# A change to a kernel

A Trainium2 kernel in raw Bass. Each change is traced through the code before it is run; then its result is given, and at the end why.

## The inputs

From the reference program:

~~~python
D_MODEL = 1024
BATCH = 1
SEQ = 256
DEPTH = 2
CTX_LEN = 256
GRID_W = 64
EPS = 1e-6
BR_WIDTH = D_MODEL // 2
N_BRANCH = 3
DA_SUB = 64
DA_VDIM = 2 * DA_SUB
DA_HEADS = BR_WIDTH // DA_VDIM
DA_QK = DA_HEADS * 2 * DA_SUB
BLOCK_Q = 128
ROPE_BASE = 10000.0
ROPE_NF = DA_SUB // 4
HY_WIDTH = BR_WIDTH
HY_SHORT = 3
HY_BANDS = 16
HY_EMB = 1 + 2 * HY_BANDS
HY_HIDDEN = 64
HY_TARGET = 1e-2
HY_FAST_DECAY = 0.3
HY_SLOW_DECAY = 1.5
HY_MIN_DECAY = math.log(HY_TARGET) / HY_SLOW_DECAY
HY_MAX_DECAY = math.log(HY_TARGET) / HY_FAST_DECAY
GM_WIDTH = BR_WIDTH
GM_GROUPS = 8
GM_CHUNK = 128
COL_K = 0
COL_V = COL_K + DA_QK
COL_Q = COL_V + BR_WIDTH
COL_GA = COL_Q + DA_QK
COL_HY = COL_GA + BR_WIDTH
COL_GB = COL_HY + 3 * HY_WIDTH
COL_GM = COL_GB + BR_WIDTH
COL_GC = COL_GM + 2 * GM_WIDTH
COL_MG = COL_GC + BR_WIDTH
COL_END = COL_MG + N_BRANCH * D_MODEL
DEPTH_2 = 1
HEAD_DIM = 64
ROPE_DIM = HEAD_DIM // 4
ROPE_THETA = 500000.0
NORM_EPS = 1e-6
ATTN_SCALE = HEAD_DIM ** -0.5
def setup_inputs(seed=0):
    out = dict(first_inputs(seed))
    for name, value in second_inputs(seed + 1).items():
        if name != "x":
            out[name + "_2"] = value
    return out
def setup_inputs(seed=0):
    import zlib
    import numpy as np
    out = dict(_drawn_inputs(seed))
    spreads = {}
    factors = {'ada_b': 2.77,
     'da_lambda': 6.628,
     'da_subln': 5.5,
     'hy_short_b': 3.892,
     'gm_ln_g': 8.0,
     'gm_ln_b': 8.0,
     'gm_bs': 3.044,
     'nsa_q_gain_2': 6.534,
     'nsa_kc_gain_2': 8.0,
     'nsa_ks_gain_2': 8.0,
     'nsa_kw_gain_2': 8.0,
     'nsa_pe_k_2': 8.0,
     'nsa_pe_v_2': 3.997,
     'moba_q_gain_2': 6.482,
     'moba_k_gain_2': 7.4,
     'g_ple_2': 3.849}
    for name, (base, spread) in spreads.items():
        noise = np.random.default_rng([zlib.crc32(name.encode()), seed]).standard_normal(out[name].shape)
        drawn = base * np.exp(spread * noise) if base else spread * noise
        out[name] = __import__('jax').numpy.asarray(drawn.astype(out[name].dtype))
    for name, factor in factors.items():
        out[name] = (out[name] * factor).astype(out[name].dtype)
    return out
~~~

## The kernel

This version passes the check below. Parts that the changes do not touch are left out, as marked.

~~~python
import math
import numpy as np
import concourse.bass as bass
from concourse import mybir
F32 = mybir.dt.float32
F32R = mybir.dt.float32r
I32 = mybir.dt.int32
ACT = mybir.ActivationFunctionType
ALU = mybir.AluOpType
AXX = mybir.AxisListType.X
P = 128
D = 1024
KT = D // P
# ... lines 14 to 18 left out
DEPTH = 2
# ... lines 20 to 26 left out
LN_FILL = [[3, 3, 3, 3], [3, 3]]
EARLY_SEL = 10
KEPT_SEL = 6
CROSS_SUMS = (18, 20, 22, 24, 25, 27, 29, 31)
CROSS_SQ = ((0, 1, 2, 3, 4), (5,), (6, 7), ())
# ... lines 32 to 38 stand in the diff
ROPE = ((0, 3), (3, 6), (6, 8))
D_FF = 2816
FT = D_FF // P
NCMP = 15
NEG = -1e30
# ... lines 44 to 48 left out
CONST_A = [("ident", P, P), ("mean_all", P, P), ("eps", P, 1), ("zero", P, 1), ("ones", P, 1), ("mean_col", P, 15 + P),
           ("ada_b0", P, 24), ("ada_b1", P, 24), ("norm_pre0", P, 8), ("norm_pre1", P, 8), ("norm_post0", P, 8), ("norm_post1", P, 8),
           ("subln0", P, 1), ("subln1", P, 1), ("lambda", P, 512)]
CONST_B = [("hy_z", 33, TOK)] + [(f"hy_{n}{l}", r, c) for l in range(DEPTH) for n, r, c in
# ... lines 53 to 75 left out
def plan():
# ... lines 77 to 102 left out
    for l in range(DEPTH):
# ... lines 104 to 186 left out
class Kernel:
# ... lines 188 to 191 left out
    def __init__(self, nc, ins, out):
        self.nc, self.ins, self.out = nc, ins, out
# ... lines 194 to 199 left out
        M, G = self.M, self.G
# ... lines 201 to 205 left out
    def mark(self, sem, *key):
        self.count[sem] = self.count.get(sem, 0) + 1
        if self.dry:
            assert key not in self.table, key
            self.table[key] = (sem, self.count[sem])
            return None, 1
        assert self.table[key] == (sem, self.count[sem]), key
        return self.sems[sem], 1
    def at(self, *key):
        if self.dry:
            return None, 0
        sem, value = self.table[key]
        return self.sems[sem], value
    def landing(self, name):
        if self.dry:
            assert name not in self.table
            self.table[name] = 16
            return None, 16
        return self.sems["in_" + name], 16
    def landed(self, name):
        if self.dry:
            return None, 0
        return self.sems["in_" + name], self.table[name]
# ... lines 229 to 235 left out
    def raw_landed(self, t):
# ... lines 237 to 240 left out
        return self.sems[f"raw{t % RAW}"], 16 * ((t - FRONT) // RAW + 1)
# ... lines 242 to 248 left out
    def memory(self):
        nc, sb = self.nc, self.sb
        self.G = [nc.alloc_psum_tensor(f"gemm_bank{i}", [P, 512], F32) for i in range(4)]
        self.M = [nc.alloc_psum_tensor(f"misc_bank{i}", [P, 512], F32) for i in range(4)]
# ... lines 253 to 256 left out
        at = nc.sbuf_base
# ... lines 258 to 260 left out
        at = nc.sbuf_base
        self.arena = sb("arena", [P, 24, ALL])
        self.arena_r = nc.alloc_sbuf_tensor_at("arena_r", [P, 24, ALL], F32R, offset=at)
        at = nc.sbuf_base
        self.y = sb("y", [P, 12, ALL])
        self.y_r = nc.alloc_sbuf_tensor_at("y_r", [P, 12, ALL], F32R, offset=at)
        self.tmp = sb("tmp", [P, 5, ALL])
        self.shared = sb("shared", [P, 2048])
        self.stat = sb("stat", [P, 40])
        self.sq_sum = sb("sq_sum", [P, ALL])
# ... lines 271 to 276 left out
        self.lam_e = [sb(f"lam_e{l}", [P, 4]) for l in range(DEPTH)]
# ... lines 278 to 285 left out
        self.const_a = sb("const_a", [P, sum(c for _, _, c in CONST_A)])
# ... lines 287 to 356 left out
    def pe_feature_joined(self, T, bank, hi, lo, begun=None):
        s = 1 if T.kind in ("ffg", "ffu") else 0
        for k in range(KT):
# ... lines 360 to 363 left out
            m = self.pe.matmul(bank[:, 0:TOK], lo[:, c], self.hi(k, s), start=False, stop=(k == KT - 1))
# ... lines 365 to 390 left out
    def pe_feature(self, T, bank, hi, lo, begun=None, col=0):
        if T.kind == "wout":
            h_hi, h_lo = ([half[:, k, 0:T.n] for k in range(KT)] for half in (self.mh, self.ml))
        elif T.l:
            h_hi, h_lo = ([half(k, 0) for k in range(KT)] for half in (self.hi, self.lo))
        else:
            h_hi, h_lo = ([half[:, k, 0:T.n] for k in range(KT)] for half in (self.hhi, self.hlo))
        for i in range(KT):
# ... lines 399 to 403 left out
            m = self.three(bank[:, 0:T.n], hi[:, c], lo[:, c], h_hi[k], h_lo[k], i == 0, i == KT - 1)
        return m
    def pe_tiles(self, n):
        for _ in range(n):
            self.pe_tile(self.tiles[self.pe_next])
            self.pe_next += 1
    def pe_tile(self, T):
# ... lines 411 to 418 left out
        if kind == "ada":
# ... lines 420 to 422 left out
            raw, bank = self.raw_tile(T.t), self.ada_bank(T)
# ... lines 424 to 428 left out
            for kk in range(2):
                c = 32 * ((2 * q + kk) % 4)
                m = pe.matmul(bank[c:c + 32, :], self.cond_w[:, 2 * q + kk, :], raw[:, kk * BR:(kk + 1) * BR], start=(q < 2), stop=(q >= 2), tile_position=(0, c))
# ... lines 432 to 523 left out
        return self.M[2] if (T.l, T.j[0]) in ASIDE else self.G[T.use % 4]
# ... lines 525 to 530 left out
    def pe_sum(self, stage, k, n, first=None, last=None):
# ... lines 532 to 535 left out
        first, last = k == 0 if first is None else first, k == KT - 1 if last is None else last
        self.pe.wait_ge(*self.at("sq", stage, k))
        self.pe.matmul(self.sum_bank.get(stage, self.M[0])[:, 0:n], self.c["mean_all"], self.tmp[:, k % 2, 0:n], start=first, stop=last).then_inc(*self.mark("pe_sum", "summed", stage, k))
    def pe_pooled(self, stage, n):
        bank = self.sum_bank.get(stage, self.M[0])[:, 0:n]
        self.pe.wait_ge(*self.at("pooled", stage, KT - 2))
# ... lines 542 to 557 stand in the diff
        pe, c = self.pe, self.c
        hid = self.hid(l)
        if s:
            pe.wait_ge(*self.at("hid", l, 0))
        pe.matmul(self.M[1][0:64, 0:TOK], c[f"hy_w{s + 1}{l}"], hid if s else c["hy_z"], start=True, stop=True).then_inc(*self.mark("pe_filter", "hid_mm", l, s))
    def pe_taps(self, l):
        pe, hid = self.pe, self.hid(l)
        pe.wait_ge(*self.at("hid", l, 1))
        pe.wait_ge(*self.landed(f"hy_w3{l}"))
        for part in range(2):
            for t in range(2):
                if l == 0 and part and t:
                    pe.wait_ge(*self.at("root", "x0", 1))
                pe.matmul(self.tap_bank(l, 2 * part + t)[:, :], hid[:, t::2], self.hy_w3[:, part * BR:(part + 1) * BR], start=True, stop=True).then_inc(*self.mark("pe_filter", "taps_mm", l, 2 * part + t))
    def tap_bank(self, l, i):
        return self.M[i if l else (i + 1) % 4]
    def tap_rows(self, l):
        b = 16 if l else 0
        return self.arena[:, b:b + 4, :], self.arena[:, b + 4:b + 8, :], self.y[:, 0:4, :] if l else self.arena[:, 8:12, :]
    def pe_tap_norm(self, l):
        pe, sq = self.pe, self.tap_rows(l)[1][:, 0, :]
        pe.wait_ge(*self.at("tap_add", l))
        for i in range(BT):
            m = pe.matmul(self.M[l][:, i:i + 1], sq[:, i * P:(i + 1) * P], self.c["ones"], start=True, stop=True)
# ... lines 582 to 586 left out
    def pe_spec(self, l):
# ... lines 588 to 590 left out
        pe.wait_ge(*self.landed("dft"))
# ... lines 592 to 595 left out
                pe.matmul(self.spec_bank(l, 2 * part + par)[:, :], self.dft[:, par, part * P:(part + 1) * P], sd[:, 2 * part + par, :], start=True, stop=True).then_inc(*self.mark("pe_filter", "spec_mm", l, 2 * part + par))
    def pe_front(self):
        pe = self.pe
        pe.wait_ge(*self.landed("const_h"))
        self.pe_hidden(0, 0)
# ... lines 601 to 610 stand in the diff
        tiles = self.tiles[FRONT:FRONT + 4]
        for step, (i, k) in enumerate(QUAD):
            T = tiles[i]
            s, c = T.t % SPLIT, slice(k * P, (k + 1) * P)
            if k == 0:
# ... lines 616 to 623 left out
            if step in QUAD_ADA:
                self.pe_tiles(2)
            elif step == QUAD_HIDDEN:
                self.pe_hidden(0, 1)
            elif step in QUAD_TURN:
                self.pe_turn(*ASIDE[QUAD_TURN.index(step)])
        assert self.pe_next == FRONT
# ... lines 631 to 633 left out
    def half(self, s):
        return slice(s * TOK, (s + 1) * TOK)
    def pe_cross_sum(self, s, k):
        self.pe.wait_ge(*self.at("sq", ("res", 0, s), k))
        self.pe.matmul(self.M[0][:, self.half(s)], self.c["mean_all"], self.tmp[:, k % 2, self.half(s)], start=(k == 0), stop=(k == KT - 1)).then_inc(*self.mark("pe_sum", "summed", ("res", 0, s), k))
# ... lines 639 to 663 left out
    def pe_cross_step(self, T, k, side):
        w, s = slice(k * P, (k + 1) * P), T.t % SPLIT
        return self.three(self.G[T.use % 4][:, self.half(side)], self.whi[:, s, w], self.wlo[:, s, w], self.hi(k, side), self.lo(k, side), k == 0, k == KT - 1)
# ... lines 667 to 674 left out
    def pe_first(self):
# ... lines 676 to 682 left out
        self.pe.wait_ge(*self.landed("const_b"))
# ... lines 684 to 759 left out
    def pe_conv(self, l):
        pe, seqs = self.pe, 1 if l else 2
        hy, ut, freq = self.arena[:, 0:12, :], self.arena[:, 12:16, :], self.freq
        self.pe_tiles(1)
        pe.wait_ge(*self.at("head_out", l, 3))
        pe.wait_ge(*self.landed("idft"))
# ... lines 766 to 790 left out
    def pe_gmlp(self, l):
        pe, ntt = self.pe, 2 if l else 4
        vt = self.arena[:, 20:24, :]
        for t in range(ntt):
# ... lines 795 to 798 left out
            if t == 0:
                pe.wait_ge(*self.landed(f"gm_ws{l}"))
                pe.wait_ge(*self.at("conv_y", l, 0 if l else 1, BT - 1))
            for j in range(BT):
                for g in range(2):
                    half = slice(g * 64, g * 64 + 64)
# ... lines 805 to 910 left out
    def pe_pair_values(self, p):
        i, j = divmod(p, 4)
        pe, mm, bank, n = self.pe, self.pe.matmul, self.pair_banks[p % 2][0], i + 1
# ... lines 914 to 930 left out
    def pe_block2(self):
        pe, mm = self.pe, self.pe.matmul
        b = self.M[1]
        pe.wait_ge(*self.landed("head_spread"))
        pe.wait_ge(*self.landed("ck_w2"))
        pe.wait_ge(*self.landed("cv_w2"))
# ... lines 937 to 1018 left out
    def tensor_program(self):
# ... lines 1020 to 1022 left out
        for l in range(DEPTH):
# ... lines 1024 to 1026 left out
    def act_sq(self, stage, k, n, src):
        if k >= 2:
            self.act.wait_ge(*(self.at("pooled", stage, max(1, k - 2)) if stage in POOLED else self.at("summed", stage, k - 2)))
        return self.act.activation(self.tmp[:, k % 2, 0:n], src, ACT.Square)
    def act_root(self, stage, n):
        self.act.wait_ge(*self.at("summed", stage, KT - 1))
        self.act.activation(self.tmp[:, 2, 0:n], self.sum_bank.get(stage, self.M[0])[:, 0:n], ACT.Sqrt, bias=self.c["eps"]).then_inc(*self.mark("act_root", "root", stage))
    def act_hi(self):
        t, act = self.act_next, self.act
        if t < len(self.tiles) and self.tiles[t].kind != "ada":
            act.wait_ge(*self.raw_landed(t))
            if t >= FRONT + SPLIT:
# ... lines 1039 to 1041 left out
    def act_tiles(self, n, split=True):
        for _ in range(n):
            if split:
                self.act_hi()
            self.act_tile(self.tiles[self.act_done])
            self.act_done += 1
    def act_tile(self, T):
        act, kind, l, j, n = self.act, T.kind, T.l, T.j, T.n
        b = self.G[T.use % 4]
        if kind == "ada":
            g, q = j
            if q == 3:
                act.wait_ge(*self.at("used", T.t))
                if (l, g) == self.LATE_ADA[0]:
                    act.wait_ge(*self.at("lam_sum", DEPTH - 1))
                elif T.t >= FRONT:
# ... lines 1058 to 1085 left out
        elif kind == "hy":
            act.wait_ge(*self.at("used", T.t))
            act.activation(self.arena[:, j, 0:n], b[:, 0:n], ACT.Identity, bias=self.sw[l][:, j, 3:4], scale=self.sw[l][:, j, 1:2]).then_inc(*self.mark("act_hy", "hy_mid", l, j))
# ... lines 1089 to 1111 left out
        elif kind == "wout":
            act.wait_ge(*self.at("used", T.t))
            act.wait_ge(*self.at("mod_gate", l))
            self.act_sq(("out", l), j, n, b[:, 0:n]).then_inc(*self.mark("act_sq", "sq", ("out", l), j))
# ... lines 1116 to 1119 left out
        elif kind == "head":
# ... lines 1121 to 1124 left out
            act.activation(self.tmp[:, 0, (j % 2) * TOK:(j % 2 + 1) * TOK], b[:, 0:TOK], ACT.Square).then_inc(*self.mark("act_evac", "evac", T.use))
# ... lines 1126 to 1138 left out
        elif kind == "wout2":
            if j >= 2:
                act.wait_ge(*self.at("pooled", "g_ffn", max(1, j - 2)))
            act.wait_ge(*self.at("evac", T.use))
            act.activation(self.tmp[:, j % 2, 0:TOK], self.x[:, j, 0:TOK], ACT.Square).then_inc(*self.mark("act_sq", "sq", "g_ffn", j))
# ... lines 1144 to 1168 left out
    def kept(self, k):
        return self.arena[:, k if k < KT else k + 8, TOK:ALL]
    def act_hidden(self, l, s):
        self.act.wait_ge(*self.at("hid_arg", l, s))
        self.act.activation(self.hid(l), self.tmp[0:64, 3, TOK:ALL], ACT.Sin).then_inc(*self.mark("act_filter", "hid", l, s))
    def act_tap_sq(self, l):
        act, (taps, sq, _) = self.act, self.tap_rows(l)
        act.wait_ge(*self.at("taps", l))
        for n in range(4):
            act.activation(sq[:, n, :], taps[:, n, :], ACT.Square).then_inc(*self.mark("act_filter", "tap_sq", l, n))
# ... lines 1179 to 1186 left out
    def act_front(self):
        act = self.act
        act.wait_ge(*self.landed("const_a"))
        act.activation(self.stat[:, 38:39], self.c["eps"], ACT.Sqrt, bias=self.c["zero"])
        act.wait_ge(*self.at("cond_silu"))
# ... lines 1192 to 1206 stand in the diff
        self.act_tiles(1, split=False)
        self.act_tiles(3)
        self.act_tap_sq(0)
        self.act_tiles(2)
        self.act_tap_root(0)
# ... lines 1212 to 1215 left out
        self.act.wait_ge(*self.landed("const_b"))
    def act_exps(self, l, u):
        nkeys, c = self.units(l)[u][0][2], 10 * (u % 2)
        self.act.wait_ge(*self.at("maxima", l, u))
        for m in range(2):
            self.act.activation(self.tmp[:, m, 0:nkeys], self.M[m][:, 0:nkeys], ACT.Exp, bias=self.stat[:, c + 2 + m:c + 3 + m], scale=0.125, accum_out=self.stat[:, c + 4 + m:c + 5 + m]).then_inc(*self.mark("act_exp", "exp", l, u, m))
    def act_attention(self, l):
# ... lines 1223 to 1226 left out
        for u in range(n):
# ... lines 1228 to 1239 left out
            elif u % 2:
                self.act_tiles(1, split=False)
# ... lines 1242 to 1247 left out
        for h in range(HEADS):
            act.activation(self.tmp[:, (0, 1, 3, 4)[h], 0:nt], self.y[:, h, 0:nt], ACT.Square).then_inc(*self.mark("act_att", "head_sq", l, h))
# ... lines 1250 to 1252 left out
    def act_conv(self, l):
        act, seqs = self.act, 1 if l else 2
        self.act_tiles(2)
        for i in range(2 * seqs):
            act.wait_ge(*self.at("u_turned", l, i))
            act.activation(self.arena[:, 12 + i, :], self.M[i][:, :], ACT.Copy).then_inc(*self.mark("act_conv", "ut", l, i))
        self.act_tiles(1)
        for c in range(BT):
            act.activation(self.y[:, 4 + c, 0:seqs * TOK], self.arena[:, 4 + c, 0:seqs * TOK], ACT.Identity, bias=self.c["zero"], scale=self.c[f"hy_bias{l}"][:, c:c + 1]).then_inc(*self.mark("act_conv", "biased", l, c))
        for s in range(seqs):
            for part in range(2):
                act.wait_ge(*self.at("fwd", l, s, part, 1))
                if s:
                    act.wait_ge(*self.at("split", l, s - 1, part))
# ... lines 1267 to 1272 left out
    def act_gmlp(self, l):
# ... lines 1274 to 1279 left out
        for t in range(ntt - 1):
            self.act_tiles(LN_FILL[l][t])
        if l == 0:
            self.act_tiles(1, split=False)
        self.act_tiles(LN_FILL[l][-1] - (l == 0))
# ... lines 1285 to 1296 stand in the diff
            t = self.tmp[:, (0, 1, 3, 4)[k % 4], :]
# ... lines 1298 to 1303 stand in the diff
        act.wait_ge(*self.at("mod" if k >= KT // 2 else "mod_begun", 0))
        if k >= 4:
            act.wait_ge(*self.at("h", 0, k - 4))
        for s in range(2):
            c = slice(s * TOK, (s + 1) * TOK)
            m = act.activation(t[:, c], self.arena[:, 12 + k, c], ACT.Identity, scale=self.modA[:, k, s:s + 1], bias=self.mods[0][:, k, s:s + 1])
# ... lines 1310 to 1314 left out
    def act_cross_sq(self, s, k):
        self.act.wait_ge(*self.at("x_new", 0, s, k))
        if k >= 2:
            self.act.wait_ge(*self.at("summed", ("res", 0, s), k - 2))
        self.act.activation(self.tmp[:, k % 2, self.half(s)], self.x[:, k, self.half(s)], ACT.Square).then_inc(*self.mark("act_sq", "sq", ("res", 0, s), k))
    def act_cross_root(self, stage, s):
        self.act.activation(self.tmp[:, 2, self.half(s)], self.M[0][:, self.half(s)], ACT.Sqrt, bias=self.c["eps"]).then_inc(*self.mark("act_root", "root", stage, s))
    def act_cross_h(self, s):
        for k in range(KT):
            self.act.wait_ge(*self.at("h_sum", 1, s, k))
            self.act.activation(self.hi(k, s), self.tmp[:, (0, 1, 3, 4)[k % 4], self.half(s)], ACT.Identity, bias=self.mods[1][:, k, s:s + 1]).then_inc(*self.mark("act_half", "h_hi", 1, s, k))
    def act_cross(self):
        act = self.act
        act.wait_ge(*self.at("summed", ("out", 0), KT - 1))
# ... lines 1329 to 1336 left out
        act.wait_ge(*self.at("summed", ("res", 0, 0), KT - 1))
# ... lines 1338 to 1344 left out
        act.wait_ge(*self.at("summed", ("res", 0, 1), KT - 1))
        self.act_cross_root(("res", 0), 1)
        self.act_cross_h(1)
    def act_block1(self, l):
        act, n = self.act, TOK if l else ALL
        if l:
            self.act_tiles(1, split=False)
# ... lines 1352 to 1371 left out
        for o in range(KT):
# ... lines 1373 to 1375 left out
            if l == 0 and o in (1, 3):
                self.act_hidden(1, o // 2)
# ... lines 1378 to 1383 left out
        for k in range(KT):
            act.wait_ge(*self.at("x_new", l, k))
            self.act_sq(("res", l), k, n, self.x[:, k, 0:n]).then_inc(*self.mark("act_sq", "sq", ("res", l), k))
# ... lines 1387 to 1394 left out
    def act_cmp_turn(self, which):
        use = self.extra["turn", which]
        self.act.wait_ge(*self.at("cmp_turned", which))
        hid, to = self.G[use % 4][:, 0:4 * NCMP].rearrange("p (o n) -> p o n", o=2), self.cmp_hid[:]
        if which == "v":
            hid, to = hid.unsqueeze(2).broadcast_to([P, 2, 4, 2 * NCMP]), self.cmp_every
        self.act.activation(to, hid, ACT.Copy, scale=0.5).then_inc(*self.mark("act_evac", "evac", use))
# ... lines 1402 to 1409 left out
    def act_pair_exps(self, p):
        i, j = divmod(p, 4)
        act, st = self.act, self.pair_stat[p % 2]
        for ab in range(2):
            act.wait_ge(*self.at("maxima2", p, ab))
            for kind in range(3):
                c = 3 * ab + kind
                m = act.activation(self.E[:, ab, kind, 0:P * (i + 1)], self.score(p, ab, kind), ACT.Exp, bias=st[:, c:c + 1], scale=self.factor[:, i, j, ab, kind:kind + 1], accum_out=st[:, 6 + c:7 + c])
# ... lines 1418 to 1422 left out
    def act_block2(self):
# ... lines 1424 to 1439 left out
        act.activation(kc_r, b[:, 0:NCMP], ACT.Square).then_inc(*self.mark("act_cmp", "kc_sq"))
# ... lines 1441 to 1450 left out
        act.activation(self.Ec, self.Ec, ACT.Exp).then_inc(*self.mark("act_cmp", "cmp_exp"))
# ... lines 1452 to 1468 left out
        act.wait_ge(*self.landed("ple"))
# ... lines 1470 to 1474 left out
        for i, o in enumerate(self.DORDER):
# ... lines 1476 to 1479 left out
            self.act_sq("g_ple", i, TOK, self.x[:, o, 0:TOK]).then_inc(*self.mark("act_sq", "sq", "g_ple", i))
            if i in (4, 7):
                self.act_tiles(1)
        self.act_root("g_ple", TOK)
        self.act_tiles(KT)
    def scalar_program(self):
        act, ins = self.act, self.ins
# ... lines 1487 to 1493 stand in the diff
        for l in range(DEPTH):
            self.act_block1(l)
        self.act_block2()
        assert self.act_done == len(self.tiles)
    def own(self, ins):
        self.dve_steps += 1
        ins.then_inc(*self.mark("dve_own", "own", self.dve_steps))
# ... lines 1501 to 1511 left out
    def dve_tiles(self, n, split=True):
        for _ in range(n):
            if split:
# ... lines 1515 to 1517 left out
    def dve_tile(self, T):
        dve, kind, l, j, n = self.dve, T.kind, T.l, T.j, T.n
        b = self.G[T.use % 4]
        if kind == "hy":
            sw = self.sw[l]
            o3 = self.arena[:, j, 0:n].rearrange("p (s t) -> p s t", s=n // TOK)
# ... lines 1524 to 1535 left out
        elif kind == "sel":
            br, pair, o = j
            th, acc = self.tmp[:, T.use % 2, 0:n], self.y[:, 2 * pair + o, 0:n]
            dve.wait_ge(*self.at("sel_tanh", T.use))
            if br == 0:
                dve.scalar_tensor_tensor(acc, th, 1.0, b[:, 0:n], ALU.add, ALU.mult).then_inc(*self.mark("dve_evac", "evac", T.use))
            else:
                self.own(dve.scalar_tensor_tensor(th, th, 1.0, b[:, 0:n], ALU.add, ALU.mult))
                dve.tensor_tensor(acc, acc, th, ALU.add).then_inc(*self.mark("dve_evac", "evac", T.use))
            if br == 2 and 2 * pair + o:
                self.dve_merged(l, 2 * pair + o - 1, n)
        elif kind == "term" and l and 4 * j[0] + j[1] < KEPT_SEL:
            dve.wait_ge(*self.at("used", T.t))
            for o in range(2):
                k = 2 * j[1] + o
                acc, th, term = self.y[:, k, 0:n], self.kept(KT * j[0] + k), self.G[(T.use + o) % 4][:, 0:n]
                if j[0] == 0:
                    dve.scalar_tensor_tensor(acc, th, 1.0, term, ALU.add, ALU.mult).then_inc(*self.mark("dve_evac", "evac", T.use + o))
                else:
                    self.own(dve.scalar_tensor_tensor(th, th, 1.0, term, ALU.add, ALU.mult))
                    dve.tensor_tensor(acc, acc, th, ALU.add).then_inc(*self.mark("dve_evac", "evac", T.use + o))
# ... lines 1557 to 1575 left out
                    dve.scalar_tensor_tensor(self.lo(k, 0), self.acc2[:, k, :], 0.5, self.hi(k, 0).bitcast(F32), ALU.mult, ALU.subtract).then_inc(*self.mark("dve_half", "merged", 2, k))
# ... lines 1577 to 1608 left out
        self.dve.scalar_tensor_tensor(self.ml[:, k, 0:n], self.y[:, k, 0:n], 0.5, self.mh[:, k, 0:n].bitcast(F32), ALU.mult, ALU.subtract).then_inc(*self.mark("dve_half", "merged", l, k))
# ... lines 1610 to 1617 left out
        self.dve.scalar_tensor_tensor(self.al[:, f, :], th, 0.5, self.ah[:, f, :].bitcast(F32), ALU.mult, ALU.subtract).then_inc(*self.mark("dve_half", "ffn_lo", f))
    def dve_half(self, gain, k, s):
        self.dve.wait_ge(*self.at("hn_hi", gain, k))
        self.dve.scalar_tensor_tensor(self.lo(k, s), self.x[:, k, 0:TOK], self.c[gain][:, k:k + 1], self.hi(k, s).bitcast(F32), ALU.mult, ALU.subtract).then_inc(*self.mark("dve_half", "hn", gain, k))
    def dve_turned(self, l, g):
        aside = (l, g) in ASIDE
        bank = self.M[3] if aside else self.G[self.extra["ada", l, g] % 4]
        self.dve.wait_ge(*self.at("ada_turn", l, g))
        strips = bank[:, :].rearrange("p (m q s) -> p m s q", m=4, q=4)[:, :, 0:2, :]
        m = self.dve.tensor_reduce(self.mods[l][:, 4 * g:4 * g + 4, :], strips, AXX, ALU.add)
        if aside:
            m.then_inc(*self.mark("dve_turned", "turned", l, g))
        else:
            m.then_inc(*self.mark("dve_evac", "evac", self.extra["ada", l, g]))
# ... lines 1632 to 1644 left out
    def dve_hidden(self, l, s):
        v, c = self.dve, self.c
        arg, k = self.tmp[0:64, 3, TOK:ALL], self.tmp[0:64, 4, 0:TOK]
        v.wait_ge(*self.at("hid_mm", l, s))
        self.own(v.tensor_scalar(arg, self.M[1][0:64, 0:TOK], c[f"hy_b{s + 1}{l}"], c[f"hy_freq{l}"][:, s:s + 1], ALU.add, ALU.mult))
        self.dve_sine(arg, k).then_inc(*self.mark("dve_filter", "hid_arg", l, s))
    def dve_taps(self, l):
        v, a = self.dve, self.tap_rows(l)[0]
        v.wait_ge(*self.landed(f"hy_decay{l}"))
# ... lines 1654 to 1660 left out
    def dve_tap_add(self, l):
        v, sq = self.dve, self.tap_rows(l)[1]
        v.wait_ge(*self.at("tap_sq", l, 3))
        self.own(v.tensor_tensor(sq[:, 0:2, :], sq[:, 0:2, :], sq[:, 2:4, :], ALU.add))
        v.tensor_tensor(sq[:, 0, :], sq[:, 0, :], sq[:, 1, :], ALU.add).then_inc(*self.mark("dve_filter", "tap_add", l))
# ... lines 1666 to 1680 left out
            if part:
                m = v.scalar_tensor_tensor(k[:, 1, :], even, -1.0, odd, ALU.mult, ALU.add)
            else:
                m = v.tensor_tensor(k[:, 1, :], even, odd, ALU.subtract)
            m.then_inc(*self.mark("dve_filter", "kern", l, part))
# ... lines 1686 to 1709 stand in the diff
        self.dve_next = FRONT
    def dve_lambdas(self):
        v = self.dve
        for l in range(DEPTH):
            v.wait_ge(*self.at("lam_exp", l))
            e = self.lam_e[l]
            self.own(v.tensor_tensor(e[:, 2:3], e[:, 1:2], e[:, 0:1], ALU.subtract))
            v.tensor_scalar(e[:, 3:4], e[:, 2:3], -(0.8 - 0.6 * math.exp(-0.3 * l)), None, ALU.add).then_inc(*self.mark("dve_mod", "lam", l))
    def dve_first(self):
        self.dve_tiles(2, split=False)
# ... lines 1720 to 1726 left out
        self.dve.wait_ge(*self.landed("const_b"))
    def dve_trig(self, i, part):
        v, arg, k = self.dve, self.tmp[:, 3, 0:TOK], self.tmp[:, 4, 0:TOK]
        if part == 0:
            v.wait_ge(*(self.at("trig", 0) if i else self.landed("pos")))
# ... lines 1732 to 1751 left out
    def dve_attention(self, l):
# ... lines 1753 to 1757 left out
        for u in range(n):
# ... lines 1759 to 1761 left out
            v.tensor_tensor(st[:, c + 7:c + 8], st[:, c + 7:c + 8], self.lam_e[l][:, 3:4], ALU.mult)
# ... lines 1763 to 1775 left out
            elif u:
                self.dve_tiles(2, split=False)
                self.dve_tiles(1)
            if l == 0 and u in (4, 8, 12):
                self.dve_turned(*self.LATE_ADA[u // 4 - 1])
                if u == 8:
                    self.dve_mod_gate(0)
        if l == 0:
            self.dve_tiles(2, split=False)
            self.dve_tiles(2)
            self.dve_turned(*self.LATE_ADA[3])
# ... lines 1787 to 1797 left out
    def dve_conv(self, l):
        v, seqs = self.dve, 1 if l else 2
        n = seqs * TOK
        hy, freq, t = self.arena[:, 0:12, :], self.freq, self.tmp[:, 0:2, :]
# ... lines 1802 to 1807 left out
        for s in range(seqs):
            if s:
                v.wait_ge(*self.at("inv", l, s - 1, BT - 1))
            for part in range(2):
# ... lines 1812 to 1819 left out
                m.then_inc(*self.mark("dve_conv", "split", l, s, part))
# ... lines 1821 to 1823 left out
            v.wait_ge(*self.at("split", l, s, 0))
            v.tensor_tensor(yre, re, self.kre, ALU.mult)
            v.wait_ge(*self.at("split", l, s, 1))
# ... lines 1827 to 1853 left out
    def dve_gmlp(self, l):
# ... lines 1855 to 1865 left out
        for name in ("ln_g", "ln_b", "gm_bs"):
            v.wait_ge(*self.landed(f"{name}{l}"))
# ... lines 1868 to 1870 left out
        for t in range(ntt):
# ... lines 1872 to 1874 left out
            else:
                self.dve_tiles(early, split=False)
                self.dve_tiles(LN_FILL[l][t] - early)
            if l == 0 and t == 2:
                self.dve_turned(1, 2)
# ... lines 1880 to 1883 left out
    def dve_lambda(self, l):
        v = self.dve
        for j in range(2):
            m = v.tensor_tensor(self.lam_t[:, j, :], self.lambdas[:, l, 2 * j, :], self.lambdas[:, l, 2 * j + 1, :], ALU.mult)
        self.own(m)
        self.own(v.tensor_reduce(self.lam_e[l][:, 0:2], self.lam_t[:], AXX, ALU.add))
        v.tensor_scalar(self.subg[l][:], self.c[f"subln{l}"], 0.2 + 0.6 * math.exp(-0.3 * l), None, ALU.mult).then_inc(*self.mark("dve_mod", "lam_sum", l))
# ... lines 1891 to 1897 left out
    def dve_mod_half(self, part):
        v, mod = self.dve, self.mods[0]
        half = slice(4 * part, 4 * part + 4)
        shift_scale = mod[:, 0:16, :].rearrange("p (a k) s -> p a k s", a=2)[:, :, half, :]
        bias = self.c["ada_b0"][:, 0:16].rearrange("p (a k) -> p a k", a=2)[:, :, half].unsqueeze(3).broadcast_to([P, 2, 4, 2])
# ... lines 1903 to 1905 left out
        gain = self.both("norm_pre0", 8)[:, half, :]
        v.scalar_tensor_tensor(self.modA[:, half, :], mod[:, 8 + 4 * part:12 + 4 * part, :], 1.0, gain, ALU.add, ALU.mult).then_inc(*self.mark("dve_mod", "mod" if part else "mod_begun", 0))
# ... lines 1908 to 1912 left out
    def dve_h_sum(self, k):
# ... lines 1914 to 1916 left out
        for s in range(2):
            c = slice(s * TOK, (s + 1) * TOK)
            m = v.tensor_scalar(t[:, c], self.arena[:, 12 + k, c], A[:, k, s:s + 1], mod[:, k, s:s + 1], ALU.mult, ALU.add)
        m.then_inc(*self.mark("dve_h", "h_sum", 0, k))
    def dve_h_lo(self, k):
        v = self.dve
        v.wait_ge(*self.at("h_hi", 0, k))
        v.tensor_tensor(self.hlo[:, k, :], self.tmp[:, (0, 1, 3, 4)[k % 4], :], self.hhi[:, k, :].bitcast(F32), ALU.subtract).then_inc(*self.mark("dve_half", "h", 0, k))
    def dve_h(self):
        v = self.dve
# ... lines 1927 to 1955 stand in the diff
        self.dve_rstd({"g_mix": ("res", 1)}.get(gain, gain), TOK)
        for k in range(KT + 1):
            if k < KT:
                t = self.tmp[:, slots[k % 4], 0:TOK]
                v.scalar_tensor_tensor(t, self.x[:, k, 0:TOK], self.c[gain][:, k:k + 1], self.tmp[:, 2, 0:TOK], ALU.mult, ALU.mult).then_inc(*self.mark("dve_h", "hn_sum", gain, k))
# ... lines 1961 to 1963 left out
                v.tensor_tensor(self.lo(q, 0), self.tmp[:, slots[q % 4], 0:TOK], self.hi(q, 0).bitcast(F32), ALU.subtract).then_inc(*self.mark("dve_half", "hn", gain, q))
    def dve_cross_rstd(self, stage, s):
        r = self.tmp[:, 2, self.half(s)]
        self.dve.wait_ge(*self.at("root", stage, s))
        self.dve.reciprocal(r, r).then_inc(*self.mark("dve_rstd", "rstd", stage, s))
        self.dve.wait_ge(*self.at("rstd", stage, s))
    def dve_cross_new(self, s, k):
        v, c = self.dve, self.half(s)
# ... lines 1972 to 1974 left out
    def dve_cross_h(self, s):
        v, c, mod = self.dve, self.half(s), self.mods[1]
# ... lines 1977 to 1984 left out
                v.scalar_tensor_tensor(self.lo(q, s), self.tmp[:, (0, 1, 3, 4)[q % 4], c], mod[:, q, s:s + 1], self.hi(q, s).bitcast(F32), ALU.add, ALU.subtract).then_inc(*self.mark("dve_half", "h", 1, s, q))
    def dve_cross(self):
        self.dve_lo()
        self.dve_cross_rstd(("out", 0), 0)
# ... lines 1989 to 1991 left out
        self.dve_cross_rstd(("out", 0), 1)
        self.dve_cross_rstd(("res", 0), 0)
# ... lines 1994 to 1999 left out
        self.dve_cross_rstd(("res", 0), 1)
        self.dve_cross_h(1)
        self.dve_kern(1)
    def dve_block1(self, l):
        v, n = self.dve, TOK if l else ALL
        if l:
            self.dve_tiles(6, split=False)
# ... lines 2007 to 2028 left out
        if l == 0:
            self.dve_turned(1, 3)
        self.dve_tiles(6 + (24 if l else 36))
        self.dve_merged(l, KT - 1, n)
        for o in range(KT):
            self.dve_tiles(3 if l == 0 and o in WOUT_ADA else 1)
            if l == 0 and o in (0, 2):
                self.dve_hidden(1, o // 2)
            if l == 0 and o in (2, 5):
                self.dve_turned(1, 4 + o // 3)
# ... lines 2039 to 2052 left out
    def dve_compress(self, which):
        v, pe_t = self.dve, self.c[f"pe_{which}"]
        v.wait_ge(*self.at("cmp_pair", which))
        for g in range(2):
            for half in range(2):
                jj = slice(8 * half, 8 * half + 8)
                blocks = self.cmp_pair[:, g, 8 * half:8 * half + 8 * NCMP].rearrange("p (n b) -> p b n", b=8)
# ... lines 2060 to 2119 left out
        self.dve.scalar_tensor_tensor(self.halves[:, j:j + 5:4, ALL + TOK:2 * ALL], self.Y[:, :, j, :], 1.0, self.halves[:, j:j + 5:4, ALL:ALL + TOK].bitcast(F32), ALU.mult, ALU.subtract).then_inc(*self.mark("dve_half", "att_lo", j))
# ... lines 2121 to 2209 left out
        v.scalar_tensor_tensor(self.pl, self.ple, 1.0, self.ph.bitcast(F32), ALU.mult, ALU.subtract).then_inc(*self.mark("dve_half", "ple_lo"))
# ... lines 2211 to 2229 left out
    def vector_program(self):
# ... lines 2231 to 2236 left out
        for l in range(DEPTH):
# ... lines 2238 to 2240 left out
    def pool_sums(self, stage, n):
        pool, acc = self.pool, self.sq_sum[:, 0:n]
        pool.wait_ge(*self.at("sq", stage, 0))
        for k in range(1, KT - 1):
            pool.wait_ge(*self.at("sq", stage, k))
            if k > 1:
                pool.wait_ge(*self.at("pooled", stage, k - 1))
            pool.tensor_tensor(acc, self.tmp[:, 0, 0:n] if k == 1 else acc, self.tmp[:, k % 2, 0:n], ALU.add).then_inc(*self.mark("pool_sum", "pooled", stage, k))
    def pool_filter(self, l):
        self.pool.dma_start(self.hy_w3, self.ins[f"hy_w3{l}"]).then_inc(*self.landing(f"hy_w3{l}"))
        self.pool.dma_start(self.decay, self.ins["hy_decay"]).then_inc(*self.landing(f"hy_decay{l}"))
    def gpsimd_program(self):
        pool, ins = self.pool, self.ins
        for l in range(DEPTH):
            if l == 0:
                pool.wait_ge(*self.at("mod", 0))
                self.pool_filter(0)
                pool.dma_start(self.const_b[:, FILTER_COLS:], ins["const_b"][:, FILTER_COLS:]).then_inc(*self.landing("const_b"))
                pool.dma_start(self.dft, ins["dft"]).then_inc(*self.landing("dft"))
                pool.dma_start(self.idft, ins["idft"]).then_inc(*self.landing("idft"))
                pool.dma_start(self.pos[:], ins["pos"]).then_inc(*self.landing("pos"))
            pool.wait_ge(*self.at("conv_y", l, 0 if l else 1, BT - 1))
            pool.dma_start(self.ln_g, ins[f"ln_g{l}"]).then_inc(*self.landing(f"ln_g{l}"))
            pool.dma_start(self.ln_b, ins[f"ln_b{l}"]).then_inc(*self.landing(f"ln_b{l}"))
            pool.dma_start(self.gm_ws, ins[f"gm_ws{l}"]).then_inc(*self.landing(f"gm_ws{l}"))
            pool.dma_start(self.gm_bs, ins[f"gm_bs{l}"]).then_inc(*self.landing(f"gm_bs{l}"))
# ... lines 2267 to 2270 left out
        pool.wait_ge(*self.at("x_new", DEPTH - 1, KT - 1))
        pool.dma_start(self.head_spread, ins["head_spread"]).then_inc(*self.landing("head_spread"))
        pool.dma_start(self.ck_w2, ins["ck_w2"]).then_inc(*self.landing("ck_w2"))
        pool.dma_start(self.cv_w2, ins["cv_w2"]).then_inc(*self.landing("cv_w2"))
        pool.dma_start(self.ple, ins["ple"]).then_inc(*self.landing("ple"))
# ... lines 2276 to 2279 left out
    def sync_program(self):
        sp = self.sp
        sp.dma_start(self.x[:, :, 0:TOK], self.ins["x"]).then_inc(*self.landing("x"))
        sp.dma_start(self.x[:, :, TOK:ALL], self.ins["ctx"]).then_inc(*self.landing("ctx"))
        first, second = FRONT - LANDINGS, FRONT + RAW
        for t in [*range(first), *range(FRONT, second), *range(first, FRONT), *range(second, len(self.tiles))]:
            if first <= t < FRONT:
                sp.wait_ge(*self.at("used", t - LANDINGS))
# ... lines 2288 to 2293 stand in the diff
        for g in range(3):
            sp.wait_ge(*self.landed(f"out{g}"))
    def programs(self):
        self.tensor_program()
        self.scalar_program()
# ... lines 2299 to 2301 left out
def program(nc, ins, out):
    k = Kernel(nc, ins, out)
    k.pe = k.act = k.dve = k.pool = k.sp = Tally()
# ... lines 2305 to 2309 left out
    k.pe, k.act, k.dve, k.pool, k.sp = nc.tensor, nc.scalar, nc.vector, nc.gpsimd, nc.sync
# ... lines 2311 to 2321 left out
def _layout(i):
# ... lines 2323 to 2332 left out
    for l in range(DEPTH):
# ... lines 2334 to 2407 left out
    for l in range(DEPTH):
# ... lines 2409 to 2455 left out
    sp = np.zeros((32, 14, P), f)
    for n in range(14):
        for half in range(2):
            sp[2 * n + half, n, half * 64:half * 64 + 64] = 1.0
    a["head_win"], a["head_spread"] = win, sp
    a["block_mean"] = np.kron(np.eye(2, dtype=f), np.full((64, 64), 1.0 / 64, f))
    a["mean_all"], a["eps"], a["zero"], a["ones"] = np.full((P, P), 1.0 / D, f), np.full((P, 1), EPS, f), np.zeros((P, 1), f), np.ones((P, 1), f)
    a["mean_col"] = np.zeros((P, 15 + P), f)
    a["mean_col"][:, 15] = 1.0 / P
    for whole, parts in (("const_0", CONST_0), ("const_a", CONST_A), ("const_b", CONST_B)):
        packed, at = np.zeros((P, sum(c for _, _, c in parts)), f), 0
# ... lines 2467 to 2471 left out
def kernel(**inputs):
# ... lines 2473 to 2476 left out
    ins = {n: nc.dram_tensor(f"in_{n}", x.shape, mybir.dt.from_np(x.dtype), kind="ExternalInput").ap() for n, x in arrays.items()}
# ... lines 2478 to 2482 left out
~~~

## The check

Each version is built for the chip and then run in the instruction-level simulator with its race detector on. The run must end, and the outputs must be finite and agree with the reference within bounds. A version can fail by a data race, a semaphore race, a deadlock, NaN or inf, wrong values, a read of memory that it has not written, or a refusal by the build. The simulator fills memory that was never written with NaN and refuses most reads of bytes that still belong to an earlier tile.

## Change 1, to the kernel above

~~~diff
--- before.py
+++ after.py
@@ -32,7 +32,7 @@
 CROSS_KEYS = ((0, 0), (1, 0), (2, 0), (0, 1), (1, 1), (3, 0), (2, 1), (3, 1))
 FRONT_ADA = (0, 2, 1, 3)
 ASIDE = ((0, 1), (0, 3))
-QUAD_ADA, QUAD_TURN, QUAD_HIDDEN = (2, 5, 8, 11), (7, 13), 4
+QUAD_ADA, QUAD_TURN, QUAD_HIDDEN = (2, 5, 7, 9), (8, 11), 4
 FRONT = 4 * len(FRONT_ADA)
 LANDINGS = 8
 WOUT_ADA = {0: (4, (0, 1)), 1: (4, (2, 3)), 3: (5, (0, 1)), 4: (5, (2, 3))}
@@ -542,16 +542,18 @@
         self.pe.matmul(bank, self.c["mean_all"], self.sq_sum[:, 0:n], start=True, stop=False)
         self.pe.wait_ge(*self.at("sq", stage, KT - 1))
         self.pe.matmul(bank, self.c["mean_all"], self.tmp[:, (KT - 1) % 2, 0:n], start=False, stop=True).then_inc(*self.mark("pe_sum", "summed", stage, KT - 1))
+    def first_square(self, s, k):
+        return self.arena[:, 12 + k, self.half(s)]
     def pe_first_sum(self, k):
         self.pe.wait_ge(*self.at("sq", "x0", 0, k))
-        self.pe.matmul(self.M[0][:, self.half(0)], self.c["mean_all"], self.tmp[:, k % 2, self.half(0)], start=(k == 0), stop=(k == KT - 1)).then_inc(*self.mark("pe_sum", "summed", "x0", 0, k))
+        m = self.pe.matmul(self.M[0][:, self.half(0)], self.c["mean_all"], self.first_square(0, k), start=(k == 0), stop=(k == KT - 1))
+        if k == KT - 1:
+            m.then_inc(*self.mark("pe_sum", "summed", "x0", 0))
     def pe_first_pooled(self):
-        pe, bank = self.pe, self.M[0][:, self.half(1)]
+        pe = self.pe
         pe.wait_ge(*self.at("root", "x0", 0))
-        pe.wait_ge(*self.at("pooled", "x0", KT - 2))
-        pe.matmul(bank, self.c["mean_all"], self.sq_sum[:, self.half(1)], start=True, stop=False)
-        pe.wait_ge(*self.at("sq", "x0", 1, KT - 1))
-        pe.matmul(bank, self.c["mean_all"], self.tmp[:, (KT - 1) % 2, self.half(1)], start=False, stop=True).then_inc(*self.mark("pe_sum", "summed", "x0", 1, KT - 1))
+        pe.wait_ge(*self.at("pooled", "x0", KT - 1))
+        pe.matmul(self.M[0][:, self.half(1)], self.c["mean_all"], self.sq_sum[:, self.half(1)], start=True, stop=True).then_inc(*self.mark("pe_sum", "summed", "x0", 1))
     def hid(self, l):
         return self.tmp[0:64, 3, 0:TOK] if l else self.y[0:64, 0, 0:TOK]
     def pe_hidden(self, l, s):
@@ -601,10 +603,11 @@
         pe.wait_ge(*self.landed("const_a"))
         for k in range(KT):
             self.pe_first_sum(k)
-        self.pe_tiles(5)
+        self.pe_tiles(2)
         self.pe_first_pooled()
+        self.pe_tiles(4)
         self.pe_turn(0, 0)
-        self.pe_tiles(3)
+        self.pe_tiles(2)
         self.pe_turn(0, 2)
     def pe_quad(self):
         pe, n = self.pe, 0
@@ -1192,15 +1195,12 @@
         for s in range(2):
             act.wait_ge(*self.landed(("x", "ctx")[s]))
             for k in range(KT):
-                if k >= 2:
-                    act.wait_ge(*(self.at("pooled", "x0", max(1, k - 2)) if s else self.at("summed", "x0", 0, k - 2)))
-                act.activation(self.tmp[:, k % 2, self.half(s)], self.x[:, k, self.half(s)], ACT.Square).then_inc(*self.mark("act_sq", "sq", "x0", s, k))
-            if s:
-                self.act_tiles(4, split=False)
-            act.wait_ge(*self.at("summed", "x0", s, KT - 1))
+                act.activation(self.first_square(s, k), self.x[:, k, self.half(s)], ACT.Square).then_inc(*self.mark("act_sq", "sq", "x0", s, k))
+        for s in range(2):
+            act.wait_ge(*self.at("summed", "x0", s))
             self.act_cross_root("x0", s)
         self.act_hidden(0, 0)
-        self.act_tiles(4, split=False)
+        self.act_tiles(8, split=False)
         for _ in range(AHEAD + FRONT):
             self.act_hi()
     def act_first(self):
@@ -1285,12 +1285,7 @@
     def act_h(self):
         for k in range(KT):
             if k == KT // 2:
-                self.act_tiles(4, split=False)
-                self.act_hidden(0, 1)
-                for l in range(DEPTH):
-                    self.act.wait_ge(*self.at("lam_sum", l))
-                    self.act.activation(self.lam_e[l][:, 0:2], self.lam_e[l][:, 0:2], ACT.Exp).then_inc(*self.mark("act_mod", "lam_exp", l))
-                self.act_tiles(4, split=False)
+                self.act_tiles(8, split=False)
             if k % 2:
                 self.act_h_sum(k)
             self.act.wait_ge(*self.at("h_sum", 0, k))
@@ -1298,6 +1293,10 @@
             self.act.activation(self.hhi[:, k, :], t, ACT.Copy).then_inc(*self.mark("act_half", "h_hi", 0, k))
             if k in (1, 2):
                 self.act_hi()
+        self.act_hidden(0, 1)
+        for l in range(DEPTH):
+            self.act.wait_ge(*self.at("lam_sum", l))
+            self.act.activation(self.lam_e[l][:, 0:2], self.lam_e[l][:, 0:2], ACT.Exp).then_inc(*self.mark("act_mod", "lam_exp", l))
     def act_h_sum(self, k):
         act, t = self.act, self.tmp[:, (0, 1, 3, 4)[k % 4], :]
         act.wait_ge(*self.at("normed", k))
@@ -1487,7 +1486,7 @@
         self.act_next = self.act_done = 0
         act.dma_start(self.const_0, ins["const_0"]).then_inc(*self.landing("const_0"))
         act.dma_start(self.const_b[0:64, 0:FILTER_COLS], ins["const_b"][0:64, 0:FILTER_COLS]).then_inc(*self.landing("const_h"))
-        act.dma_start(self.const_a[:], ins["const_a"]).then_inc(*self.landing("const_a"))
+        act.dma_start(self.const_a[:, 0:-512], ins["const_a"][:, 0:-512]).then_inc(*self.landing("const_a"))
         act.wait_ge(*self.landed("const_0"))
         act.activation(self.cond_w[:], self.cond, ACT.Tanh, scale=0.5).then_inc(*self.mark("act_mod", "cond_tanh"))
         self.act_front()
@@ -1686,24 +1685,25 @@
     def dve_sums(self):
         v, acc = self.dve, self.sq_sum[:, self.half(1)]
         v.wait_ge(*self.at("sq", "x0", 1, 0))
-        for k in range(1, KT - 1):
+        for k in range(1, KT):
             v.wait_ge(*self.at("sq", "x0", 1, k))
             if k > 1:
                 v.wait_ge(*self.at("pooled", "x0", k - 1))
-            v.tensor_tensor(acc, self.tmp[:, 0, self.half(1)] if k == 1 else acc, self.tmp[:, k % 2, self.half(1)], ALU.add).then_inc(*self.mark("dve_sum", "pooled", "x0", k))
+            v.tensor_tensor(acc, self.first_square(1, 0) if k == 1 else acc, self.first_square(1, k), ALU.add).then_inc(*self.mark("dve_sum", "pooled", "x0", k))
     def dve_normed(self, a, b):
         for k in range(a, b):
             self.dve.tensor_tensor(self.arena[:, 12 + k, :], self.x[:, k, :], self.tmp[:, 2, :], ALU.mult).then_inc(*self.mark("dve_x", "normed", k))
     def dve_front(self):
         v = self.dve
         self.dve_hidden(0, 0)
-        self.dve_cross_rstd("x0", 0)
         self.dve_sums()
-        self.dve_cross_rstd("x0", 1)
-        self.dve_turned(0, 0)
+        for s in range(2):
+            self.dve_cross_rstd("x0", s)
         v.wait_ge(*self.landed("x"))
         v.wait_ge(*self.landed("ctx"))
         self.dve_normed(0, 2)
+        self.dve_turned(0, 0)
+        self.dve_normed(2, 4)
         self.dve_tiles(FRONT, split=False)
         self.dve_turned(0, 2)
         self.dve_mod_half(0)
@@ -1927,29 +1927,27 @@
         self.dve_h_sum(0)
         self.dve_lo()
         self.dve_h_lo(0)
-        self.dve_normed(2, 3)
         self.dve_h_sum(2)
         self.dve_h_lo(1)
         self.dve_lo()
-        self.dve_normed(3, 4)
         self.dve_h_lo(2)
         self.dve_lo()
         self.dve_h_lo(3)
         self.dve_lo()
         self.dve_normed(4, 8)
-        self.dve_hidden(0, 1)
-        v.wait_ge(*self.landed("const_a"))
-        for l in range(DEPTH):
-            self.dve_lambda(l)
         self.dve_turned(0, 1)
         self.dve_turned(0, 3)
         self.dve_mod_half(1)
         self.dve_h_sum(4)
         self.dve_h_lo(4)
-        v.wait_ge(*self.at("hid", 0, 1))
         self.dve_h_sum(6)
         for k in range(5, KT):
             self.dve_h_lo(k)
+        v.wait_ge(*self.at("h", 0, KT - 1))
+        self.dve_hidden(0, 1)
+        v.wait_ge(*self.landed("lambda"))
+        for l in range(DEPTH):
+            self.dve_lambda(l)
         self.dve_lambdas()
     def dve_hn(self, gain):
         v, slots = self.dve, (0, 1, 3, 4)
@@ -2288,6 +2286,8 @@
             elif t >= second:
                 sp.wait_ge(*self.at("used" if self.tiles[t - RAW].kind == "ada" else "tile_lo", t - RAW))
             sp.dma_start(self.raw_tile(t), self.ins["stream"][t]).then_inc(*self.raw_sem(t))
+            if t == FRONT - 1:
+                sp.dma_start(self.c["lambda"], self.ins["const_a"][:, -512:]).then_inc(*self.landing("lambda"))
         for g, (a, b) in enumerate(((0, 4), (4, 7), (7, 8))):
             sp.wait_ge(*self.at("out", b - 1))
             sp.dma_start(self.out[:, a:b, :], self.x[:, a:b, 0:TOK]).then_inc(*self.landing(f"out{g}"))
~~~

### Trace

1. The diff, hunk by hunk.
- `QUAD_ADA` becomes (2, 5, 7, 9) and `QUAD_TURN` (8, 11). This moves ada tiles 8 to 15 and the two aside turns inside the quad.
- `first_square` places squares in arena rows 12 to 19. The first sum marks one `summed` per half, and the pooled sum is one matmul into `M[0]`.
- `pe_front` becomes 2 tiles, pooled, 4 tiles, turn, 2 tiles, turn.
- `act_front` does all 16 squares, both roots, the hidden layer, then 8 tiles.
- `act_h` runs 8 tiles at k = 4. The hidden layer and lambda exps move to the end.
- The `const_a` load loses its last 512 columns, which SP loads with semaphore `lambda`.
- `dve_sums` runs to k = 7, `dve_normed` moves earlier, and `dve_hidden(0, 1)` and the lambdas move last.

2. Squares. ACT writes `self.arena[:, 12 + k, self.half(s)]`, one place per (s, k), so dropping the slot waits loses nothing among squares. Does `dve_normed` overwrite rows still being read? For half 0, the k = 7 matmul increments `summed`; matmuls complete in order on TensorE, ACT roots after it, and DVE waits on `root`. For half 1, DVE waits on `pooled` 1 to 6 and then `root`, "x0", 1, which follows PE's wait on `pooled` 7. Both halves are ordered. Whether raw landings use rows 12 to 19 is in left-out lines.

3. Sums. At k = 1 DVE reads squares 0 and 1 after waiting on `sq` 0 and 1. At k = 4 it waits on `sq` 4 and `pooled` 3; at k = 7, on `sq` 7 and `pooled` 6. PE waits on `pooled` 7, exactly the new last mark. `M[0]` half 1 is written after `root`, "x0", 0, so the ACT read of half 0 is over.

4. Front deadlock? PE needs root 0 and pooled 7. ACT supplies root 0 after PE's eight sums, and DVE supplies pooled 7 after `hid_mm`, PE's first matmul. ACT then waits on `summed`, "x0", 1, which PE issues without waiting on an ACT tile. PE's `turn(0, 0)` follows tile 5, and its evacuation is ACT tile 3, after the roots. Tiles total 2 + 4 + 2 = 8. No cycle appears.

5. Constants. `dve_lambda` now waits on `lambda` instead of `const_a`, yet reads `subln`. DVE has waited on `root`, which ACT issues after `act.wait_ge(*self.landed("const_a"))`, so `subln` has landed. Columns -512: are the last entry, ("lambda", P, 512). SP issues that load after `used` 7, which does not depend on lambda.

6. The moved hidden layer writes `tmp` slots 3 and 4. These hold h for k = 6 and 7. `v.wait_ge(*self.at("h", 0, KT - 1))` follows `h_lo(7)`, which itself waits on `h_hi` 7, so both readers are done. The removed wait on `hid`, 0, 1 protected slot 3 before `h_sum(6)`; that sum now comes earlier. Later, DVE waits on `lam_exp`, which ACT issues after its hidden read. This reuse is ordered.

7. The quad, by hand. `FRONT_ADA = (0, 2, 1, 3)`, so tiles 8 to 11 are group 1 and 12 to 15 are group 3. `ASIDE` holds both groups, and the printed bank line is `return self.M[2] if (T.l, T.j[0]) in ASIDE else self.G[T.use % 4]`. Both groups therefore accumulate in `M[2]`.

Old order: step 2 ran tiles 8 and 9, step 5 tiles 10 and 11, step 7 `turn(0, 1)`, step 8 tiles 12 and 13, step 11 tiles 14 and 15, step 13 `turn(0, 3)`. The turn consumes ACT's evacuation of group 1, so PE was past that read of `M[2]` before tile 12.

New order: step 5 runs tiles 10 and 11, step 7 tiles 12 and 13, step 8 `turn(0, 1)`, step 9 tiles 14 and 15, step 11 `turn(0, 3)`.

8. What does tile 12 do at step 7? It has q = 0, so kk = 0 and 1 give c = 0 and 32, with `start=(q < 2)` true. Partitions 0 to 63 of `M[2]` are overwritten. Tile 13 overwrites 64 to 127. ACT evacuates group 1 at tile 11 after `act.wait_ge(*self.at("used", T.t))`.

When does ACT get there? `act_h` calls `self.act_tiles(8, split=False)` only at k = 4, after four `h_hi` steps and the `act_hi` calls. PE's own order between tiles 11 and 12 is no fence against ACT. The Trainium skill's PSUM page says a TensorE write and a ScalarE read on one bank and quadrant at once collide without arbitration, and address order does not help.

9. Does anything else order it? `used` of tile 11 goes PE to ACT. Steps 6 and 7 may wait on h, but no printed h wait follows ACT's tile 11: for k < 4 they precede it, and k ≥ 4 cannot be needed here because ACT's k = 4 half waits for tile 15 at step 9. The `pe_tile` lines around the ada branch are partly left out, so an explicit wait there cannot be excluded; the printed lines show none.

10. ACT's staging for group 3: tile 15 is used at step 9, after `turn(0, 1)` at 8, so that order survives. Reuse of `M[3]` by `turn(0, 3)` depends on left-out turn lines; the `turned` mark exists for it. Steps 2, 5, 7, 9, 4, 8 and 11 are disjoint, so no branch of the `elif` chain is skipped.

11. Weighing. The square, constant and hidden moves close on printed waits. The order between ACT's read of group 1 and tile 12's write to `M[2]` came from the turn, and the change puts tile 12 ahead of it. The forecast is a data race on `M[2]`, met in the quad; the remaining doubt is a wait in the left-out ada lines.

Verdict before the run: it fails with a data race (chance of passing: 40 in 100).

### Result

The version passed the check. It also gave the right result on a Trainium2 chip.

## Why change 1 passed

A near version failed with a data race:

~~~text
RaceCondition: Single-core race (core 0)
WRITE(tmp) without proper synchronization with prior op READ(tmp) which is DVE instruction #55, but this WRITE is only synchronized with DVE instructions through #53.
Prior Instruction I-11437 : DVE TensorTensor wait:S[act_half]>=7 out=[dt.float32r@halves_set+6656:[[8192, 128], [1, 512]]] in=[dt.float32@tmp_set+1536:[[2560, 128], [1, 512]], dt.float32@halves_set+6144:[[8192, 128], [1, 512]]] op=AluOpType.subtract  update:S[dve_half]++1
[cut]
~~~

From that version to this one:

~~~diff
--- before.py
+++ after.py
@@ -1944,4 +1944,5 @@
         for k in range(5, KT):
             self.dve_h_lo(k)
+        v.wait_ge(*self.at("h", 0, KT - 1))
         self.dve_hidden(0, 1)
         v.wait_ge(*self.landed("lambda"))
~~~

The easiest place to break was the reuse of `tmp` slots 3 and 4 by the moved `dve_hidden(0, 1)`. `dve_h_lo(6)` and `dve_h_lo(7)` read whole slots 3 and 4, through `self.tmp[:, (0, 1, 3, 4)[k % 4], :]`. `dve_hidden` then writes `arg`, which is `self.tmp[0:64, 3, TOK:ALL]`, and takes `k` from slot 4.

`v.wait_ge(*self.at("h", 0, KT - 1))` holds them apart. `dve_h_lo(7)` increments `h`, 0, 7 and `dve_h_lo(6)` came earlier on the same `dve_half` count.

The near version lacks only that line. Its named prior read starts at `tmp_set+1536`, slot 3 of 512, and waits for `act_half` at 7, so it is `dve_h_lo(6)`. The message leaves the write unnamed; it is likely the `tensor_scalar` into `arg`. That write was ordered only through DVE #53, short of #55.

The rule comes from the message: the checker wants synchronization, a wait or an explicit drain, between a DVE read and a later overwrite, even on one engine. The VectorE page measures only a same-engine read-after-write as unsafe. Whether the near version goes wrong on a chip is not run.

The trace in hindsight. Step 11 went wrong, on a premise from step 7. Step 7 said that the turn at old step 7 put PE past ACT's read of `M[2]` before tile 12, without a printed line of `pe_turn` to show it. Step 8 is true, and step 9 rightly left open a wait in the left-out ada lines; step 11 then took the turn for the only order and forecast a race. Step 1 also misread the constants: `QUAD_ADA` keeps steps 2 and 5, so tiles 8 to 11 stay where they were and only tiles 12 to 15 and the two turns move. A changed order in `QUAD_ADA` alters when `pe_tile` is called; it removes no wait inside that function, whose ada branch the change leaves alone. The diff prints no removed wait for this bank, so the suspicion should have stayed open at low weight.

Another quad risk was a deadlock through `h`, and printed lines close it. The old DVE order ran `dve_turned(0, 3)`, from old step 13, before `dve_h_sum(4)`. So steps up to 13 need no h from k = 4 on, and the new steps 9 and 11 fall within that.

Step 6 named the right line, but its reason was loose: the wait on `h_hi` 7 shows only that `dve_h_lo(7)` may start. Completion is what the `h` increment shows.

To carry over. When DVE work that reuses scratch is moved behind other DVE readers of the same slots, check for a wait that shows the last reader's completion, as its own mark does here, or an explicit drain, before the first overwrite. When only call order changes, name a removed or bypassed wait before forecasting a race.
